# A change to a kernel

A Trainium2 kernel in raw Bass. Each change is traced through the code before it is run; then its result is given, and at the end why.

## The inputs

From the reference program:

~~~python
D_MODEL = 1024
BATCH = 1
SEQ = 512
DEPTH = 2
DEC_BATCH = 8
DEC_SEQ = 8
PAST_LEN = 512
PAGE_SIZE = 128
N_MIXERS = 2
N_NSA_LAYERS = (DEPTH + 1) // 2
N_GDN_LAYERS = DEPTH // 2
NSA_HEAD_DIM = 64
NSA_HEADS = D_MODEL // NSA_HEAD_DIM
NSA_KV_GROUPS = 4
NSA_Q_WIDTH = NSA_HEADS * NSA_HEAD_DIM
NSA_KV_WIDTH = NSA_KV_GROUPS * NSA_HEAD_DIM
NSA_N_KV = 6
NSA_CACHED = 4
NSA_IN = NSA_Q_WIDTH + NSA_N_KV * NSA_KV_WIDTH + 3 * NSA_HEADS
CMP_BLOCK = 32
CMP_STRIDE = 16
SEL_BLOCK = 64
SEL_TOP_N = 8
WINDOW = 512
NSA_Q_BLOCK = 64
FORCE_BONUS = 1e4
REL_BUCKETS = 32
REL_MAX_DIST = 128
GDN_HEAD_K = 128
GDN_HEAD_V = 128
GDN_QK_HEADS = D_MODEL // GDN_HEAD_K
GDN_V_HEADS = 2 * GDN_QK_HEADS
GDN_QK_W = GDN_QK_HEADS * GDN_HEAD_K
GDN_V_W = GDN_V_HEADS * GDN_HEAD_V
GDN_CONV = 4
GDN_CONV_CH = 2 * GDN_QK_W + GDN_V_W
GDN_IN = GDN_CONV_CH + GDN_V_W + 2 * GDN_V_HEADS
GDN_CHUNK = 64
FFN_HIDDEN = 4 * D_MODEL
RMS_EPS = 1e-6
NEG_INF = -1e30
~~~

The reference program's inputs, by name, type and shape:

~~~text
x_prompt: float32 [1, 512, 1024]
x_sample: float32 [8, 8, 1024]
cache_kv: float32 [1, 40, 128, 4, 4, 64]
cache_win: float32 [1, 8, 512, 2, 4, 64]
state_ssm: float32 [1, 8, 16, 128, 128]
state_conv: float32 [1, 8, 3, 4096]
page_table: int32 [8, 4]
rel_bias: float32 [32, 16]
norm_mix: float32 [2, 1024]
norm_ffn: float32 [2, 1024]
norm_final: float32 [1024]
nsa_w_in: float32 [1, 1024, 2608]
nsa_w_out: float32 [1, 1024, 1024]
nsa_cmp_w1: float32 [1, 2, 32, 64, 64]
nsa_cmp_w2: float32 [1, 2, 64, 64]
nsa_cmp_pe: float32 [1, 2, 32, 64]
gdn_w_in: float32 [1, 1024, 6176]
gdn_conv_w: float32 [1, 4, 4096]
gdn_a_log: float32 [1, 16]
gdn_dt_bias: float32 [1, 16]
gdn_norm_w: float32 [1, 128]
gdn_w_out: float32 [1, 2048, 1024]
ffn_w1: float32 [2, 1024, 4096]
ffn_w2: float32 [2, 4096, 1024]
~~~

## The kernel

This version passes the check below. Parts that the changes do not touch are left out, as marked.

~~~python
from contextlib import ExitStack
import numpy as np
import concourse.bass as bass
from concourse import mybir
F32 = mybir.dt.float32
I32 = mybir.dt.int32
ALU = mybir.AluOpType
ACT = mybir.ActivationFunctionType
AX = mybir.AxisListType.X
D = 1024
KD = D // 128
TP = 512
# ... lines 13 to 20 left out
CB, CST = 32, 16
# ... lines 22 to 27 left out
SLOTS = 4
# ... lines 29 to 31 left out
def constants():
# ... lines 33 to 49 left out
    e = CST * np.arange(NC)[None, None, :] + CB - 1
# ... lines 51 to 54 left out
    out["blk_no"] = np.broadcast_to(np.arange(1, 9, dtype=np.float32), (128, 8))
    out["seq_of"] = ((r[:, None] // 8) == np.arange(8)[None, :]).astype(np.float32)
    c0, s0 = np.arange(128) * CST, np.arange(9) * 64
    ov = np.minimum(c0[:, None] + CB, s0[None] + 64) - np.maximum(c0[:, None], s0[None])
    out["overlap"] = np.maximum(ov, 0).astype(np.float32) / CB
# ... lines 60 to 81 left out
def release_semaphores(S, keep=()):
# ... lines 83 to 86 left out
    S.held = kept
class Dense:
    def __init__(self, S, name, weights, kslots):
# ... lines 90 to 93 left out
        self.loaded = [S.sem(f"{name}_w{i}_loaded") for i in range(SLOTS)]
# ... lines 95 to 103 left out
        self.S, self.kslots = S, kslots
# ... lines 105 to 107 left out
def dense_prefetch(sp, S, nxt, prev=None):
    for u in range(SLOTS):
        if prev is not None:
            v = prev.units - SLOTS + (u - prev.units) % SLOTS
# ... lines 112 to 114 left out
def dense_loads(sp, S, d):
# ... lines 116 to 127 left out
    for v in range(SLOTS, min(body, d.units)):
        refill(v, v % SLOTS, chunks_done(v - SLOTS) if d.kslots <= SLOTS else None)
    if iters > 1:
        per = 2 * d.body_groups()
        with sp.Fori(1, iters) as it:
            for v in range(body):
                prev = v - SLOTS
                refill(it * body + v, v % SLOTS, it * per + 2 * (prev // d.kslots + 1))
    for v in range(iters * body, d.units):
        if v >= SLOTS and v >= body:
            refill(v, v % SLOTS, chunks_done(v - SLOTS))
def dense_products(pe, S, d, moving, scaled=None):
# ... lines 140 to 142 left out
    def group(it, g):
        for ks in range(d.kslots):
            v = g * d.kslots + ks
            slot = v % SLOTS
            uses = body // SLOTS
            if isinstance(it, int):
                pe.wait_ge(d.loaded[slot], 16 * (it * uses + v // SLOTS + 1))
            else:
                pe.wait_ge(d.loaded[slot], it * (16 * uses) + 16 * (v // SLOTS + 1))
# ... lines 152 to 176 left out
def dense_chunks(eng, S, d, emit, after=None):
# ... lines 178 to 211 left out
def norm_tensor(pe, S, n):
    for k in range(KD):
        pe.wait_ge(n.squared, k + 1)
        for half in range(2):
            mm = S.nc.tensor.matmul(S.pairs[:, 0, half, :], S.ones[:], S.xn[:, k, half * HT:half * HT + HT],
                                    start=k == 0, stop=k == KD - 1)
    mm.then_inc(n.summed, 1)
def norm_vector(dve, S, n):
    v = S.nc.vector
    dve.wait_ge(n.summed, 1)
    v.tensor_scalar(S.rstd[:, 1].rearrange("p (h t) -> p h t", h=2), S.pairs[:, 0], 1.0 / D, EPS, ALU.mult, ALU.add).then_inc(n.mean, 1)
# ... lines 223 to 228 left out
def setup_stage(S):
    nc = S.nc
    with ExitStack() as ctx:
        sb = lambda name, shape: ctx.enter_context(nc.sbuf_tensor(name, shape, F32))
# ... lines 233 to 235 left out
        loaded, ones_set = S.sem("setup_loaded"), S.sem("ones_set")
# ... lines 237 to 267 left out
        def _(pool):
            nc.gpsimd.memset(S.ones[:], 1.0).then_inc(ones_set, 1)
# ... lines 270 to 282 left out
            pe.wait_ge(n.mean, 1)
            pe.wait_ge(rev_in, 16 * (H + 1))
            for b in range(8):
                nc.tensor.matmul(S.ps[:, b, :], S.c("flip"), toep_rev[:, 512 * b:512 * b + 512], start=True,
                                 stop=True).then_inc(flip_mm, 1)
            pe.wait_ge(flip_free, 2)
            nc.tensor.matmul(S.ps[:, 0, :], S.c("flip8"), rows_rev[:, 0:512], start=True, stop=True)
            nc.tensor.matmul(S.ps[:, 1, 0:TD], S.c("flip8"), rows_rev[:, 512:512 + TD], start=True,
                             stop=True).then_inc(flip_mm, 1)
        @block.vector
        def _(dve):
            dve.wait_ge(line_mm, 1)
            nc.vector.tensor_copy(line[:, 0:512], S.ps[0:16, 0, :]).then_inc(line_sb, 1)
            nc.vector.tensor_copy(line[:, 512:LREV], S.ps[0:16, 1, 0:LREV - 512]).then_inc(line_sb, 1)
            dve.wait_ge(loaded, 80)
            dve.wait_ge(x_in, 16)
            norm_vector(dve, S, n)
            for b in range(8):
                dve.wait_ge(flip_mm, b + 1)
                nc.vector.tensor_copy(S.toep[:, 2 * b:2 * b + 2, :].rearrange("p a b -> p (a b)"),
                                      S.ps[:, b, :]).then_inc(flip_free, 1)
            dve.wait_ge(flip_mm, 9)
            nc.vector.tensor_copy(S.rowb[:, 0:512], S.ps[:, 0, :]).then_inc(flip_free, 1)
            nc.vector.tensor_copy(S.rowb[:, 512:520], S.ps[:, 1, 0:TD]).then_inc(flip_free, 1)
            dve.wait_ge(flip_free, 10)
def nsa_in_stage(S):
    nc = S.nc
    d = S.dense["nsa_in"]
    gates_mm, gates_done = S.sem("gates_mm"), S.sem("gates_done")
    gates_out, kv_out, copied = S.sem("gates_out"), S.sem("kv_out"), S.sem("win_copied")
    gates_back = S.sem("gates_back")
    S.kv_out, S.copied, S.cmp_w1_in = kv_out, copied, S.sem("cmp_w1_in")
    with nc.Block() as block:
        @block.sync
        def _(sp):
            dense_loads(sp, S, d)
            for u in range(SLOTS):
                sp.wait_ge(d.product, 2 * (d.units - SLOTS + (u - d.units) % SLOTS + 1))
                sp.dma_start(S.ring[:, u], S.dram["cmp_w1"][:, 2048 * u:2048 * u + 2048]).then_inc(S.cmp_w1_in, 16)
            sp.wait_ge(d.bank_free, 4 + 20)
            sp.dma_start(S.out["kv"], S.qkv[:, 8:20, :]).then_inc(kv_out, 16)
            sp.wait_ge(gates_done, 2)
            sp.dma_start(S.gate_dram[:], S.gates[0:TS, PT, :]).then_inc(gates_out, 16)
            sp.wait_ge(gates_out, 16)
            a = S.gate_dram[0:1, :]
            for h in range(H):
                sp.dma_start(S.gate_rows[8 * h:8 * h + 8, :].rearrange("p (n b) -> p n b", b=3),
                             bass.AP(a.tensor, 3 * h, [[3 * H, TD], [3 * H * TD, NSEQ], [1, 3]])).then_inc(gates_back, 16)
            sp.wait_ge(gates_back, 16 * H)
        @block.gpsimd
        def _(pool):
            pool.dma_start(S.out["win_old"], S.dram["win_rows"][:, TD:, :]).then_inc(copied, 16)
        @block.scalar
        def _(act):
            dense_chunks(act, S, d, lambda c, ps: nc.scalar.activation(chunk(S.qkv, c), ps, ACT.Copy)
                         .then_inc(d.bank_free, 1))
            act.wait_ge(gates_mm, PT + 1)
            nc.scalar.activation(S.gates[:, 0:PT, :], S.ps[:, 0, 0:PT * 48].rearrange("p (i c) -> p i c", c=48),
                                 ACT.Sigmoid).then_inc(gates_done, 1)
            nc.scalar.activation(S.gates[0:TS, PT, :], S.ps[0:TS, 0, PT * 48:PT * 48 + 48],
                                 ACT.Sigmoid).then_inc(gates_done, 1)
        @block.tensor
        def _(pe):
            dense_products(pe, S, d, lambda k: S.xn[:, k])
            pe.wait_ge(d.bank_free, 4 + 20)
            for i in range(PT + 1):
                w = min(128, T - 128 * i)
                for k in range(KD):
                    mm = nc.tensor.matmul(S.ps[0:w, 0, 48 * i:48 * i + 48], S.xn[:, k, 128 * i:128 * i + w],
                                          S.gatew[:, k, :], start=k == 0, stop=k == KD - 1)
                mm.then_inc(gates_mm, 1)
def compress_stage(S):
    nc = S.nc
    NS = NSEQ + 1
    with ExitStack() as ctx:
        sb = lambda name, shape, dt=F32: ctx.enter_context(nc.sbuf_tensor(name, shape, dt))
        w1 = S.ring[:].rearrange("p s (i c) -> p s i c", c=128).rearrange("p (k a) i c -> p k (a i) c", k=2)
        w2 = sb("cmp_w2", [128, 2, 128])
        pe_rows = sb("cmp_pe", [128, 2, CB])
        raw = [sb("cmp_raw", [128, NS, PAST])[:],
# ... lines 363 to 368 stand in the diff
        prompt_in = S.sem("cmp_prompt_in")
        pe_mm, pe_done = S.sem("cmp_pe_mm"), S.sem("cmp_pe_done")
        first_mm, silu_done = S.sem("cmp_first_mm"), S.sem("cmp_silu_done")
        second_mm, stored = S.sem("cmp_second_mm"), S.sem("cmp_stored")
        def load_pages(eng, queue, u):
            with eng.Fori(0, NSEQ) as n:
                for j in range(queue, NPG, 2):
                    page = eng.value_load(S.pages[0:1, bass.ds(n * NPG + j, 1)], min_val=0, max_val=S.npool - 1)
                    eng.dma_start(raw[u % 2][:, bass.ds(n, 1), PAGE * j:PAGE * j + PAGE],
                                  S.dram["cache_cmp"][u, bass.ds(page, 1)].rearrange("a p t -> p a t")
                                  ).then_inc(raw_in[queue][u % 2], 16)
        block = ctx.enter_context(nc.Block())
        @block.sync
        def _(sp):
            sp.dma_start(S.pages[:], S.dram["pages"]).then_inc(pages_in, 16)
            sp.dma_start(w2[:], S.dram["cmp_w2"]).then_inc(weights_in, 16)
            sp.dma_start(pe_rows[:], S.dram["cmp_pe"]).then_inc(weights_in, 16)
            sp.wait_ge(pages_in, 16)
            for u in range(4):
                if u >= 2:
                    sp.wait_ge(first_mm, u - 1)
                load_pages(sp, 0, u)
            sp.wait_ge(S.kv_out, 16)
            sp.wait_ge(S.copied, 16)
        @block.tensor
# ... lines 394 to 404 stand in the diff
                    nc.tensor.matmul(S.ps[:, 2 + u, 0:NS * NC], w2[:, 0, :], hid[:, u, :], start=True,
                                     stop=True).then_inc(second_mm, 1)
                    return
                if u == 3:
                    pe.wait_ge(stored, 3)
                for n in range(NS):
                    mm = nc.tensor.matmul(S.ps[0:NC, 4 + n // 4, (n % 4) * 128:(n % 4) * 128 + 128],
                                          hid[:, u, n * NC:n * NC + NC], w2[:, 1, :], start=True, stop=True)
                mm.then_inc(second_mm, 1)
            for u in range(4):
                for queue in range(2):
                    pe.wait_ge(raw_in[queue][u % 2], 8 * NSEQ * NPG * (u // 2 + 1))
                pe.wait_ge(prompt_in, u + 1)
                if u >= 2:
                    pe.wait_ge(silu_done, u - 1)
                for i in range(CB):
# ... lines 421 to 426 stand in the diff
        @block.scalar
        def _(act):
# ... lines 429 to 439 stand in the diff
                    load_pages(act, 1, u + 2)
        @block.vector
# ... lines 442 to 449 stand in the diff
                    prompt(u + 2)
                dve.wait_ge(second_mm, u + 1)
                if u < 2:
                    nc.vector.tensor_copy(S.kc[:, :, u, :], S.ps[:, 2 + u, 0:NS * NC].rearrange("p (n c) -> p n c", c=NC)
                                          ).then_inc(stored, 1)
                else:
                    nc.vector.tensor_copy(S.vc[:, :, 128 * (u - 2):128 * (u - 2) + 128],
                                          S.ps[0:NC, 4:7, :].rearrange("p b c -> p (b c)")[:, 0:NS * 128]
                                          .rearrange("p (n c) -> p n c", c=128)).then_inc(stored, 1)
def prompt_attention_stage(S):
    nc = S.nc
    UN = PT * 4
    with ExitStack() as ctx:
        sb = lambda name, shape: ctx.enter_context(nc.sbuf_tensor(name, shape, F32))
        vtok = sb("vtok", [128, 2, PT, 256])
        qz = sb("qz", [128, 2, TP])
        qscale = sb("qscale", [128, 1])
        prob = [sb(f"prob{b}", [128, TP]) for b in range(2)]
        probt = [sb(f"probt{b}", [128, TP]) for b in range(2)]
        nmax = sb("nmax", [128, 2])
        rsum = sb("rsum", [128, PT, 2, 3])
        fac = sb("fac", [128, PT, 2, 3])
        rcp = sb("rcp", [128, PT, 2, 3])
        osc = sb("osc", [128, 6, DH])
        otok = sb("otok", [128, 2, 128])
        cneg = sb("cneg", [128, PT * NC])
        csc = sb("csc", [128, PT, 2, 40])
        cprob = sb("cprob", [128, PT, 2, NC])
        cmax = sb("cmax", [128, PT, 2])
        cprobt = sb("cprobt", [NC, 2, TP])
        sem = S.sem
        vt_mm, vt_out = sem("pa_vt_mm"), sem("pa_vt_out")
        q_in, q_used, consts = sem("pa_q_in"), sem("pa_q_used"), sem("pa_consts")
        score, biased, maxed, exped = sem("pa_score"), sem("pa_biased"), sem("pa_maxed"), sem("pa_exped")
        turned, turned_out, pv = sem("pa_turned"), sem("pa_turned_out"), sem("pa_pv")
        cscore, cstep, cexp, cready = sem("pa_cscore"), sem("pa_cstep"), sem("pa_cexp"), sem("pa_cready")
        cturned, cturned_out, cpv = sem("pa_cturned"), sem("pa_cturned_out"), sem("pa_cpv")
        comb_step, neg_set = sem("pa_comb_step"), sem("pa_neg_set")
        comb, o_tok, o_turned, o_out = sem("pa_comb"), sem("pa_o_tok"), sem("pa_o_turned"), sem("pa_o_out")
        block = ctx.enter_context(nc.Block())
        SB2, TB, OB, CBK, XB = 0, 2, 4, 6, 7
        order = [(i, half, br) for i in range(PT) for half in range(2) for br in range(2)]
        def loop(eng, body):
            with eng.Fori(0, 2) as pair:
                with eng.Fori(0, 4) as hp:
                    body(pair, hp, pair * 4 + hp)
        def width(u):
            return 128 * (order[u][0] + 1)
        @block.gpsimd
        def _(pool):
            nc.gpsimd.memset(qz[:], 0.0).then_inc(consts, 1)
            nc.gpsimd.memset(csc[:], 0.0).then_inc(consts, 1)
            nc.gpsimd.memset(qscale[:], DH ** -0.5).then_inc(consts, 1)
            pool.wait_ge(consts, 3)
            def body(pair, hp, m):
                pool.wait_ge(q_used, m * 2 + 1)
                pool.wait_ge(q_used, m * 2 + 2)
                for half in range(2):
                    p = slice(64 * half, 64 * half + 64)
                    nc.gpsimd.tensor_tensor(qz[p, half, :], S.qkv[p, bass.ds(m, 1), 0:TP].rearrange("p a t -> p (a t)"),
                                            qscale[p, :].broadcast_to([64, TP]), ALU.mult).then_inc(q_in, 1)
            loop(pool, body)
        @block.tensor
        def _(pe):
            pe.sem_inc(q_used, 2)
            pe.sem_inc(turned, 2)
            pe.sem_inc(pv, 2)
            pe.sem_inc(cpv, 1)
            pe.sem_inc(cturned, 1)
            pe.sem_inc(o_turned, 2)
            for br in range(2):
                for i in range(PT):
                    for pr in range(2):
                        mm = nc.tensor.transpose(S.ps[:, (br * PT + i) // 2, (i % 2) * 256 + pr * 128:][:, 0:128],
                                                 S.qkv[:, 14 + 4 * br + pr, 128 * i:128 * i + 128], S.c("ident"))
            mm.then_inc(vt_mm, 1)
            pe.wait_ge(vt_out, 4)
            def body(pair, hp, m):
                def qk(u):
                    i, half, br = order[u]
# ... lines 530 to 603 left out
        def _(act):
# ... lines 605 to 609 left out
            for b in range(4):
                nc.scalar.activation(vtok[:, b // 2, 2 * (b % 2):2 * (b % 2) + 2, :].rearrange("p i c -> p (i c)"),
                                     S.ps[:, b, :], ACT.Copy).then_inc(vt_out, 1)
            def body(pair, hp, m):
                def exp(u):
# ... lines 615 to 619 left out
                    nc.scalar.activation(prob[u % 2][:, 0:width(u)], S.ps[:, SB2 + u % 2, 0:width(u)], ACT.Exp,
                                         bias=nmax[:, u % 2:u % 2 + 1],
                                         accum_out=rsum[:, i, half, 1 + br:2 + br]).then_inc(exped, 1)
                def turned_copy(u):
                    act.wait_ge(turned, m * UN + u + 3)
                    act.wait_ge(pv, m * UN + u + 1)
                    nc.scalar.activation(probt[u % 2][:, 0:width(u)], S.ps[:, TB + u % 2, 0:width(u)],
                                         ACT.Copy).then_inc(turned_out, 1)
# ... lines 628 to 630 left out
                def cmp_turned(half):
# ... lines 632 to 634 left out
                    nc.scalar.activation(cprobt[:, half, :], S.ps[0:NC, CBK, :], ACT.Copy).then_inc(cturned_out, 1)
                def out_copy(i):
                    act.wait_ge(o_turned, m * PT + i + 3)
                    nc.scalar.activation(S.xn[:, bass.ds(m, 1), 128 * i:128 * i + 128].rearrange("p a t -> p (a t)"),
                                         S.ps[:, XB, 128 * (i % 2):128 * (i % 2) + 128], ACT.Copy).then_inc(o_out, 1)
# ... lines 640 to 654 left out
        def _(dve):
# ... lines 656 to 658 left out
            v.tensor_scalar(cneg[:], S.c("cmp_mask"), -NEG, NEG, ALU.mult, ALU.add).then_inc(neg_set, 1)
            dve.wait_ge(neg_set, 1)
            dve.wait_ge(consts, 3)
            mask4 = S.c("cmp_mask").rearrange("p (i c) -> p i c", c=NC).unsqueeze(2).broadcast_to([128, PT, 2, NC])
            neg4 = cneg[:].rearrange("p (i c) -> p i c", c=NC).unsqueeze(2).broadcast_to([128, PT, 2, NC])
            def body(pair, hp, m):
                def bias_max(u):
# ... lines 666 to 671 left out
                    v.tensor_tensor(tail, tail, S.toep[:, bass.ds(pair * 8 + hp + 4 * half, 1), 256 - w:256]
                                    .rearrange("p a x -> p (a x)"), ALU.add).then_inc(biased, 1)
# ... lines 674 to 676 left out
                def cmp_softmax():
# ... lines 678 to 681 left out
                    v.tensor_tensor(sc, pscore, neg4, ALU.add).then_inc(cstep, 1)
                    dve.wait_ge(cstep, c0 + 1)
                    for half in range(2):
                        near = bass.AP(csc, half * 40, [[PT * 2 * 40, 128], [88, PT], [1, 16]])
                        tb = S.toep[:, bass.ds(pair * 8 + hp + 4 * half, 1), 15:256:16].broadcast_to([128, PT, 16])
                        v.tensor_tensor(near, near, tb, ALU.add).then_inc(cstep, 1)
# ... lines 688 to 690 left out
                    v.tensor_tensor(sc, sc, cmax[:].unsqueeze(3).broadcast_to([128, PT, 2, NC]),
                                    ALU.subtract).then_inc(cstep, 1)
                def cmp_mask():
# ... lines 694 to 697 left out
                    v.tensor_reduce(rsum[:, :, :, 0], cprob[:], AX, ALU.add).then_inc(cstep, 1)
                def combine(i):
# ... lines 700 to 711 left out
                    v.tensor_tensor(osc[:], S.ps[:, OB + i % 2, 0:6 * DH].rearrange("p (b d) -> p b d", d=DH),
                                    fac[:, i].rearrange("p h b -> p (h b)").unsqueeze(2).broadcast_to([128, 6, DH]),
# ... lines 714 to 716 left out
                    v.tensor_reduce(otok[:, i % 2, :].rearrange("p (h d) -> p h d", h=2),
                                    osc[:].rearrange("p (h b) d -> p h d b", b=3), AX, ALU.add).then_inc(o_tok, 1)
# ... lines 719 to 729 left out
def decode_attention_stage(S):
    nc = S.nc
    with ExitStack() as ctx:
        sb = lambda name, shape: ctx.enter_context(nc.sbuf_tensor(name, shape, F32))
        sem = S.sem
# ... lines 735 to 766 left out
        def _(sp):
# ... lines 768 to 783 left out
            for u in range(SLOTS):
# ... lines 785 to 788 left out
        def _(pool):
# ... lines 790 to 794 left out
            for half in range(2):
                p = slice(64 * half, 64 * half + 64)
                for pair in range(2):
                    for hp in range(4):
                        r0 = 64 * pair + 32 * half + 8 * hp
                        g.tensor_tensor(qall[p, :, pair, r0:r0 + 8],
                                        S.qkv[p, 4 * pair + hp, TP:T].rearrange("p (n t) -> p n t", t=TD),
                                        qscale[p, :].unsqueeze(2).broadcast_to([64, NSEQ, TD]), ALU.mult).then_inc(q_set, 1)
# ... lines 803 to 898 left out
        def _(act):
            act.wait_ge(vn_mm, 1)
            nc.scalar.activation(vnew[:].rearrange("p r c -> p (r c)"), S.ps[0:TS, XB, :], ACT.Copy).then_inc(vn_out, 1)
# ... lines 902 to 904 left out
            for h in range(2):
                nc.scalar.activation(cprobt[:, 4 * h:4 * h + 4, :].rearrange("p n r -> p (n r)"), S.ps[0:NC, TB + h, :],
                                     ACT.Copy).then_inc(ct_out, 1)
# ... lines 908 to 911 left out
            with act.Fori(0, NSEQ // 2) as it:
                def exp(w):
# ... lines 914 to 916 left out
                    nc.scalar.activation(sc[w % 2][:], sc[w % 2][:], ACT.Exp, bias=nmax[:, w % 2:w % 2 + 1],
                                         accum_out=rsum[:, w:w + 1]).then_inc(prob, 1)
                def copies(w):
                    act.wait_ge(turned, it * 4 + w + 2)
                    act.wait_ge(pv, it * 4 + w + 1)
                    nc.scalar.activation(pt[:], S.ps[:, TB, :], ACT.Copy).then_inc(turned_out, 1)
                    nc.scalar.activation(ptn[:], S.ps[0:TS, TN, 0:128], ACT.Copy).then_inc(turned_out, 1)
                def out_copy(b):
                    act.wait_ge(o_turned, it * 2 + b + 2)
                    for half in range(2):
                        p = slice(64 * half, 64 * half + 64)
                        nc.scalar.activation(
                            S.xn[p, :, bass.ds((it * 2 + b) * TD + TP, TD)].rearrange("p (k h) t -> p k h t", k=2),
                            S.ps[p, XB, 0:128].rearrange("p (k g h t) -> p k g h t", k=2, g=2, h=4)[:, :, half], ACT.Copy).then_inc(o_out, 1)
# ... lines 931 to 939 left out
        def _(dve):
# ... lines 941 to 946 left out
            rowc = S.rowb[:, CB - 1:PAST:CST].unsqueeze(1).broadcast_to([128, NSEQ, NC])
            per_n = lambda k, m: cst[:, k, :].unsqueeze(2).broadcast_to([128, NSEQ, m])
            dve.wait_ge(cs_mm, 1)
            then(v.tensor_tensor(csc[:], S.ps[:, A, 0:256].rearrange("p (n c) -> p n c", n=NSEQ)[:, :, 0:NC], rowc, ALU.add))
# ... lines 951 to 953 left out
            then(v.tensor_reduce(cst[:, 1, :], csc[:], AX, ALU.add))
# ... lines 955 to 960 left out
            blk = S.c("blk_no").unsqueeze(1).broadcast_to([128, NSEQ, 8])
# ... lines 962 to 973 left out
            then(v.tensor_tensor(oc[:], oc[:], S.gate_rows[:].rearrange("p (n b) -> p n b", b=3)[:, :, 0:1]
                                 .broadcast_to([128, NSEQ, DH]), ALU.mult))
# ... lines 976 to 978 left out
            then(v.tensor_tensor(rowb_win[:, 0:8], rowb_win[:, 0:8], S.c("win_mask"), ALU.add))
# ... lines 980 to 982 left out
            with dve.Fori(0, NSEQ // 2) as it:
                def scores(w):
# ... lines 985 to 989 left out
                    v.tensor_tensor(s_[:, 0:PAST], S.ps[:, A + w % 2, :], rowb_win[:] if br else S.rowb[:, 0:PAST],
                                    ALU.add).then_inc(cached, 1)
                    if br == 0:
                        dve.wait_ge(new_score, it * 2 + b + 3)
                    v.tensor_tensor(s_[:, PAST:PAST + TS], S.ps[:, B + b, TS * br:TS * br + TS],
                                    newb[:, bass.ds(n, 1), :].rearrange("p a t -> p (a t)"), ALU.add).then_inc(added, 1)
                    if br == 0:
                        dve.wait_ge(cached, it * 6 + 3 * b + 1)
                        v.tensor_tensor(s_[:, 0:PAST].rearrange("p (b t) -> p b t", t=64),
                                        s_[:, 0:PAST].rearrange("p (b t) -> p b t", t=64),
                                        hit[:, bass.ds(n, 1), :].rearrange("p a b -> p (a b)").unsqueeze(2)
                                        .broadcast_to([128, NBLK, 64]), ALU.add).then_inc(cached, 1)
# ... lines 1002 to 1005 left out
                def combine(b):
# ... lines 1007 to 1013 left out
                    for g in range(4):
                        p = slice(32 * g, 32 * g + 32)
                        v.tensor_tensor(osc[p, 0:2, :], S.ps[p, OB, :].rearrange("p (r c) -> p r c", r=2)[:, :, 64 * g:64 * g + 64],
                                        fac[p, :].unsqueeze(2).broadcast_to([32, 2, DH]), ALU.mult).then_inc(comb_step, 1)
                    dve.wait_ge(comb_step, c0 + 6)
                    v.tensor_tensor(osc[:, 2, :], osc[:, 0, :], osc[:, 1, :], ALU.add).then_inc(comb_step, 1)
                    dve.wait_ge(comb_step, c0 + 7)
                    dve.wait_ge(o_turned, it * 2 + b + 1)
                    v.tensor_tensor(o2[:], osc[:, 2:3, :].broadcast_to([128, 2, DH]),
                                    oc[:, bass.ds(n, 1), :].broadcast_to([128, 2, DH]), ALU.add).then_inc(comb, 1)
# ... lines 1024 to 1028 left out
def add_to_residual(S, d, moving, norm=None, nxt=None, name=""):
    nc = S.nc
    with nc.Block() as block:
# ... lines 1032 to 1040 left out
        def _(dve):
            dense_chunks(dve, S, d, lambda c, ps: nc.vector.tensor_tensor(chunk(S.x, c), chunk(S.x, c), ps, ALU.add)
# ... lines 1043 to 1091 left out
def gdn_gates_stage(S):
# ... lines 1093 to 1095 left out
    with ExitStack() as ctx:
        sb = lambda name, shape: ctx.enter_context(nc.sbuf_tensor(name, shape, F32))
        sem = S.sem
# ... lines 1099 to 1103 left out
        S.gdn_w_in = [sem(f"gdn_w{i}_loaded") for i in range(SLOTS)]
        loaded, ab_mm, sums_mm = sem("gg_loaded"), sem("gg_ab_mm"), sem("gg_sums_mm")
        vec, lut, zeroed = sem("gg_vec"), sem("gg_lut"), sem("gg_zeroed")
        with nc.Block() as block:
            @block.sync
            def _(sp):
                sp.dma_start(abw[:], S.dram["gdn_ab_w"]).then_inc(loaded, 16)
                sp.dma_start(params[:, 0, :], S.dram["gdn_a_log"].broadcast_to([128, GV])).then_inc(loaded, 16)
                sp.dma_start(params[:, 1, :], S.dram["gdn_dt_bias"].broadcast_to([128, GV])).then_inc(loaded, 16)
# ... lines 1113 to 1115 left out
                for u in range(SLOTS):
# ... lines 1117 to 1122 left out
            def _(pe):
# ... lines 1124 to 1134 left out
                for i in range(NT):
# ... lines 1136 to 1140 left out
                    if i < PT:
                        nc.tensor.matmul(S.ps[:, 5, 16 * i:16 * i + 16], S.ones[:], g, start=True, stop=True)
                nc.tensor.matmul(S.ps[:, 6, 0:NSEQ * GV], S.ones[0:TS, :], gseq[:].rearrange("p n h -> p (n h)"),
# ... lines 1144 to 1163 left out
            def _(dve):
# ... lines 1165 to 1171 left out
                tiles = lambda a: a.unsqueeze(1).broadcast_to([128, NT, GV])
# ... lines 1173 to 1176 left out
                then(v.tensor_tensor(w[0][:], ab[:, :, 0:GV], tiles(params[:, 1, :]), ALU.add))
# ... lines 1178 to 1180 left out
                then(v.tensor_scalar(w[1][:], w[1][:], 1.0, None, ALU.add))
                dve.wait_ge(lut, 3)
                then(v.tensor_scalar(w[0][:], w[0][:], 0.0, None, ALU.max))
                then(v.tensor_tensor(w[0][:], w[0][:], w[1][:], ALU.add))
                then(v.tensor_scalar(w[0][:], w[0][:], -1.0, None, ALU.mult))
                then(v.tensor_tensor(S.gdec[:], w[0][:], tiles(params[:, 0, :]), ALU.mult))
                then(v.tensor_tensor(gseq[:], S.gdec[0:TS, PT:PT + 1, :].broadcast_to([TS, NSEQ, GV]),
                                     S.c("seq_of")[0:TS, :].unsqueeze(2).broadcast_to([TS, NSEQ, GV]), ALU.mult))
# ... lines 1189 to 1209 left out
        self.sem = {e: S.sem(f"{name}_{e}") for e in ("pe", "vec", "act")}
# ... lines 1211 to 1223 left out
def seq_total(S, hg, j):
    return S.total_seq[:, :, bass.ds(hg * 4 + j, 1)].broadcast_to([128, NSEQ, 128])
def gdn_stage(S):
# ... lines 1227 to 1230 left out
    with ExitStack() as ctx:
        sb = lambda name, shape: ctx.enter_context(nc.sbuf_tensor(name, shape, F32))
        sem = S.sem
# ... lines 1234 to 1259 left out
        hist_set, act_own, conv_pool, pe_step = (sem(f"gdn_{x}") for x in ("hist_set", "act_own", "pool_own", "pe_step"))
# ... lines 1261 to 1263 left out
        def _(sp):
            with sp.Fori(0, 4) as hg:
# ... lines 1266 to 1268 left out
                for u in range(SLOTS):
# ... lines 1270 to 1286 left out
            for u in range(SLOTS):
# ... lines 1288 to 1306 left out
        def _(pe):
            def tile_products(c, b, i, job, rows, after):
                tok = slice(128 * i, 128 * i + rows)
                bank = lambda k: S.ps[0:rows, 4 * b + k, :]
                if after:
                    wait_step(pe, c, "vec", job, "state")
                    pe.sem_inc(pe_step, 1)
# ... lines 1314 to 1321 left out
            def tile_front(c, b, i, job, levels, rows):
                seq = rows < 128
                def wait(e, job, step):
                    wait_step(pe, c, e, job, step)
                    if seq:
                        pe.sem_inc(pe_step, 1)
# ... lines 1328 to 1340 left out
                done(nc.tensor.matmul(S.ps[:, 4 * b, 0:w], S.ones[0:rows, :], flat(B["tt"], rows),
# ... lines 1342 to 1419 left out
            with pe.Fori(0, 4) as hg:
                def sum_squares(q, pair):
                    pe.wait_ge(square, hg * 4 + q + 1)
                    pe.wait_ge(chunk_out, hg * (2 * NCH) + 2 * (2 + q) + 4)
                    for half in range(2):
                        mm = nc.tensor.matmul(S.pairs[:, pair, half, :], S.ones[:], sq[q][:, half * HT:half * HT + HT],
                                              start=True, stop=True)
                    mm.then_inc(sumsq, 1)
                for u in range(SLOTS):
# ... lines 1429 to 1471 left out
                pe.sem_inc(pe_step, 1)
# ... lines 1473 to 1476 left out
                pe.sem_inc(pe_step, 1)
                for j in range(4):
                    cols = slice(128 * j, 128 * j + 128)
                    pe.wait_ge(zm_k, hg * 4 + j + 1)
                    pe.sem_inc(pe_step, 1)
                    pe.wait_ge(zm_q, hg * 4 + j + 1)
                    pe.sem_inc(pe_step, 1)
# ... lines 1484 to 1491 left out
                pe.sem_inc(pe_step, 1)
# ... lines 1493 to 1496 left out
                for j in range(4):
                    for h in range(2):
                        pe.wait_ge(ue_set, hg * 4 + j + 1)
                        pe.sem_inc(pe_step, 1)
                        if 2 * j + h >= 2:
                            pe.wait_ge(seq_add, hg * 8 + 2 * j + h - 1)
                            pe.sem_inc(pe_step, 1)
# ... lines 1504 to 1507 left out
                    pe.sem_inc(pe_step, 1)
# ... lines 1509 to 1511 left out
                pe.sem_inc(pe_step, 1)
# ... lines 1513 to 1517 left out
        def _(act):
            a_ = nc.scalar
            def tile_front(c, b, i, job, rows):
# ... lines 1521 to 1529 left out
                done(a_.activation(flat(B["t"], rows), S.ps[0:rows, 4 * b + 3, 0:w], ACT.Copy), c, "act")
                yield
                if rows == 128:
                    wait_step(act, c, "pe", job, "kcum")
                    done(a_.activation(B["a"][:].rearrange("p j t -> p (j t)"), S.ps[:, 4 * b + 3, :], ACT.Copy, scale=-1.0),
                         c, "act")
                yield
            def tile_out(c, b, i, job, hg, rows):
# ... lines 1538 to 1547 left out
                done(a_.activation(S.o[:, bass.ds(hg * 4, 4), 128 * i:128 * i + rows],
                                   S.ps[:, 4 * b + 3, 0:4 * rows].rearrange("p (j t) -> p j t", j=4), ACT.Copy,
# ... lines 1550 to 1554 left out
            with act.Fori(0, 4) as hg:
# ... lines 1556 to 1559 left out
                for k in range(NCH + 1):
                    if k in (6, 7):
                        roots((2 * k - 12, 2 * k - 11))
                    if k < NCH:
# ... lines 1564 to 1568 left out
                        a_.activation(pre[:, k, 3:3 + HT], flatp[:, 0, 0:HT], ACT.Copy).then_inc(act_own, 1)
                        a_.activation(pre[:, k, 3 + HT:3 + TP], flatp[:, 1, 0:TP - HT], ACT.Copy).then_inc(chunk_out, 1)
                        a_.activation(pre[:, k, 3 + TP:].rearrange("p (n t) -> p n t", t=TD + 3)[:, :, 3:],
                                      flatp[:, 1, TP - HT:HT].rearrange("p (n t) -> p n t", t=TD), ACT.Copy).then_inc(chunk_out, 1)
# ... lines 1573 to 1597 left out
                for j in range(4):
                    act.wait_ge(zm_used, hg * 4 + j + 1)
                    z = a_.activation(bass.AP(zm, 0, [[NSEQ * 128, 128], [128 + TD, NSEQ], [1, TD]]),
                                      S.ps[:, 3, TS * j:TS * j + TS].rearrange("p (n t) -> p n t", t=TD), ACT.Copy, scale=-1.0)
# ... lines 1602 to 1607 left out
        def _(dve):
            v = nc.vector
            def tile_front(c, b, i, job, hg, levels, rows):
# ... lines 1611 to 1617 left out
                mask = lambda name: S.c(name)[0:rows, 0:rows].unsqueeze(1).broadcast_to([rows, 4, rows])
                incl = mask("incl_seq" if seq else "incl")
                wide_ = lambda a, n: value(a).unsqueeze(2).broadcast_to([rows, 4, n])
# ... lines 1621 to 1631 left out
                kd = S.ps[0:rows, 4 * b + 1, 0:256].rearrange("p (a v) -> p a v", a=2).unsqueeze(2).broadcast_to([rows, 2, 2, 128])
# ... lines 1633 to 1638 left out
                kk = S.ps[0:rows, 4 * b + 2, 0:2 * rows].rearrange("p (a t) -> p a t", a=2).unsqueeze(2).broadcast_to([rows, 2, 2, rows])
                qk = S.ps[0:rows, 4 * b + 2, 2 * rows:4 * rows].rearrange("p (a t) -> p a t", a=2).unsqueeze(2).broadcast_to([rows, 2, 2, rows])
# ... lines 1641 to 1649 left out
                done(v.tensor_tensor(pairs(B["qdec"][:].rearrange("p j t -> p (j t)")[:, 0:w].rearrange("p (j t) -> p j t", j=4)),
                                     qkv[:, 0:2, tok].unsqueeze(2).broadcast_to([128, 2, 2, rows]),
# ... lines 1652 to 1656 left out
                done(v.tensor_tensor(sq_("tt"), sq_("tt"), mask("ident"), ALU.add), c, "vec")
                yield
                for n, lv in enumerate(levels):
# ... lines 1660 to 1665 left out
                    if n + 1 < len(levels):
                        done(v.tensor_tensor(sq_("t"), sq_("t"), bank(1), ALU.add), c, "vec")
                    done(v.tensor_tensor(sq_("tt"), sq_("tt"), bank(2), ALU.add), c, "vec")
                    own(f"it{lv}")
                    yield
            def norm_out(c, b, job, rows):
# ... lines 1672 to 1677 left out
                done(v.tensor_reduce(small[r, b, 0, :], B["kb"][r], AX, ALU.add), c, "vec")
                yield
                own("square_sum")
                done(v.tensor_scalar(small[r, b, 1, :], small[r, b, 0, :], 1.0 / 128, EPS, ALU.mult, ALU.add), c, "vec")
# ... lines 1682 to 1686 left out
                done(v.tensor_tensor(B["kb"][r], S.ps[r, bank, :].rearrange("p (j v) -> p j v", j=4),
                                     small[r, b, 2, :].unsqueeze(2).broadcast_to([r.stop - r.start, 4, 128]), ALU.mult), c, "vec")
                yield
            def tile_back(c, b, i, job, hg):
# ... lines 1691 to 1698 left out
                else:
                    done(v.tensor_tensor(state[:], state[:], S.total[:, i, bass.ds(hg * 4, 4)].unsqueeze(2)
                                         .broadcast_to([128, 4, 128]), ALU.mult), c, "vec")
                wait_step(dve, c, "pe", job, "state")
                wait_step(dve, c, "vec", job, "state_decayed")
                done(v.tensor_tensor(state[:], state[:], bank(2), ALU.add), c, "vec")
            for c in (*C, Q):
                dve.sem_inc(c.sem["vec"], len(c.vec))
            with dve.Fori(0, 4) as hg:
# ... lines 1708 to 1713 left out
                def convolve(k):
# ... lines 1715 to 1720 left out
                    for t in range(1, 4):
                        dve.wait_ge(conv1, hg * (3 * NCH) + 3 * k + t)
                        i = v.scalar_tensor_tensor(out=c_, in0=pre[:, k, t:t + CV], scalar=tap(t), in1=c_,
                                                   op0=ALU.mult, op1=ALU.add)
                        i.then_inc(conv1 if t < 3 else conv, 1)
                def guard(q, pair):
                    dve.wait_ge(sumsq, hg * 4 + q + 1)
                    v.tensor_scalar(halves(S.rstd[:, q % 2]), S.pairs[:, pair], 1e-6, None, ALU.add).then_inc(mean, 1)
# ... lines 1729 to 1775 left out
                def by_sequence(j):
                    dve.wait_ge(ue_used, hg * 4 + j + 1)
                    v.tensor_tensor(ue[j % 2], B["u"][0:TS, j:j + 1, :].broadcast_to([TS, NSEQ, 128]),
                                    S.c("seq_of")[0:TS, :].unsqueeze(2).broadcast_to([TS, NSEQ, 128]), ALU.mult).then_inc(ue_set, 1)
                by_sequence(0)
                for j in range(4):
# ... lines 1782 to 1786 left out
                    for h in range(2):
                        dve.wait_ge(seq_mm, hg * 8 + 2 * j + h + 1)
                        part = seq_state[:, j, 4 * h:4 * h + 4, :]
                        v.tensor_tensor(part, part, S.ps[:, 6 + h, :].rearrange("p (n v) -> p n v", n=4),
                                        ALU.add).then_inc(seq_add, 1)
# ... lines 1792 to 1828 left out
def build(nc, dram, out):
    S = Tiles()
    S.nc, S.dram, S.out = nc, dram, out
    with ExitStack() as ctx:
        S.held = []
        S.sem = lambda name: new_semaphore(S, name)
        sb = lambda name, shape, dt=F32: ctx.enter_context(nc.sbuf_tensor(name, shape, dt))
        S.ps = ctx.enter_context(nc.psum_tensor("ps", [128, 8, 512], F32))
        S.pairs = S.ps[:].rearrange("p (a b) c -> p a b c", b=2)[:, :, :, 0:HT]
        S.x = sb("x", [128, KD, T])
        S.xn = sb("xn", [128, KD, T])
        S.ring = sb("ring", [128, SLOTS, 8 * 256])
        S.rstd = sb("rstd", [128, 2, T])
        S.ones = sb("ones", [128, 128])
        S.cst = sb("cst", [128, dram["cst"].shape[1]])
        S.c = lambda name: S.cst[:, CCOL[name][0]:CCOL[name][1]]
        S.normw = sb("normw", [128, 5 * KD])
        S.line_dram = nc.dram_tensor("line_scratch", [H, LREV], F32)
        S.gate_dram = nc.dram_tensor("gate_scratch", [TS, 3 * H], F32)
        S.dense = DenseStages(S, {"nsa_in": 1, "nsa_out": 1, "up0": 1, "down0": 4, "gdn_z": 1, "gdn_out": 2,
                                  "up1": 1, "down1": 4})
# ... lines 1850 to 1894 left out
def inputs_on_device(v):
# ... lines 1896 to 1922 left out
    w1 = v["nsa_cmp_w1"][0].transpose(2, 0, 1, 3)
    bd = np.zeros((2, DH, 2, CB, 2, DH), np.float32)
    w2 = v["nsa_cmp_w2"][0].transpose(1, 0, 2)
    bd2 = np.zeros((2, DH, 2, 2, DH), np.float32)
    for g in range(2):
        bd[g, :, :, :, g, :] = w1
        bd2[g, :, :, g, :] = w2
    a["cmp_w1"] = bd.reshape(128, 2 * CB * 128)
# ... lines 1931 to 1959 left out
def kernel(**inputs):
# ... lines 1961 to 1964 left out
    dram = {k: nc.dram_tensor(f"in_{k}", a.shape, mybir.dt.from_np(a.dtype), kind="ExternalInput").ap() for k, a in arrays.items()}
    out = {k: nc.dram_tensor(f"out_{k}", s, F32, kind="ExternalOutput").ap() for k, s in OUTS.items()}
# ... lines 1967 to 1986 left out
~~~

## The check

Each version is built for the chip and then run in the instruction-level simulator with its race detector on. The run must end, and the outputs must be finite and agree with the reference within bounds. A version can fail by a data race, a semaphore race, a deadlock, NaN or inf, wrong values, a read of memory that it has not written, or a refusal by the build. The simulator fills memory that was never written with NaN and refuses most reads of bytes that still belong to an earlier tile. The race detector takes semaphore waits and drains, with what follows from them, as order. Queue order serves between TensorE's matmuls and transposes, except in the row-tile case below; on another engine it does not order a compute instruction's write after an earlier compute instruction's read, whatever the distance. It also counts as data races, when nothing orders them, two engines on one PSUM bank and 32-partition quadrant, reads included; two matmuls from different row tiles of one tiling mode into one bank and quadrant; and two Pool instructions in which different Q7 cores both read or both write the same 16 partitions, the cores being counted from each operand's start partition. A wait on an engine's compute instruction covers its earlier compute instructions. Most reads of SBUF or PSUM bytes last written under another tensor's name are refused, padding included.

## Change 1, to the kernel above

~~~diff
--- before.py
+++ after.py
@@ -363,6 +363,8 @@
                S.xn[:].rearrange("p k t -> p (k t)").rearrange("p (n t) -> p n t", n=NS)]
         hid = sb("cmp_hid", [128, 4, NS * NC])
         bias = sb("cmp_bias", [128, 2])
+        prod, prod_sum = sb("cmp_prod", [128, CB, 128]), sb("cmp_prod_sum", [128, 2, 128])
+        pe_step, pe_prod = S.sem("cmp_pe_step"), S.sem("cmp_pe_prod")
         weights_in = S.sem("cmp_weights_in")
         pages_in = S.sem("cmp_pages_in")
         raw_in = [[S.sem(f"cmp_raw_in_{q}{b}") for b in range(2)] for q in ("sp", "act")]
@@ -394,11 +396,10 @@
         def _(pe):
             pe.wait_ge(weights_in, 32)
             pe.wait_ge(S.cmp_w1_in, 16 * SLOTS)
-            for kind in range(2):
-                for i in range(CB):
-                    mm = nc.tensor.matmul(S.ps[:, 7, kind:kind + 1], w1[:, kind, i, :], pe_rows[:, kind, i:i + 1],
-                                          start=i == 0, stop=i == CB - 1)
-            mm.then_inc(pe_mm, 1)
+            def bias_sum(kind):
+                pe.wait_ge(pe_prod, kind + 1)
+                nc.tensor.matmul(S.ps[:, 7, kind:kind + 1], prod_sum[:, kind, :], S.ones[:, 0:1], start=True,
+                                 stop=True).then_inc(pe_mm, 1)
             def second(u):
                 pe.wait_ge(silu_done, u + 1)
                 if u < 2:
@@ -421,6 +422,8 @@
                     mm = nc.tensor.matmul(S.ps[:, u % 2, 0:NS * NC], w1[:, u // 2, i, :],
                                           raw[u % 2][:, :, i:i + CST * (NC - 1) + 1:CST], start=i == 0, stop=i == CB - 1)
                 mm.then_inc(first_mm, 1)
+                if u < 2:
+                    bias_sum(u)
                 if u:
                     second(u - 1)
             second(3)
@@ -429,11 +432,12 @@
             act.wait_ge(pages_in, 16)
             load_pages(act, 1, 0)
             load_pages(act, 1, 1)
-            act.wait_ge(pe_mm, 1)
-            nc.scalar.activation(bias[:], S.ps[:, 7, 0:2], ACT.Copy).then_inc(pe_done, 1)
-            act.wait_ge(pe_done, 1)
             for u in range(4):
                 act.wait_ge(first_mm, u + 1)
+                if u in (0, 2):
+                    act.wait_ge(pe_mm, u // 2 + 1)
+                    nc.scalar.activation(bias[:, u // 2:u // 2 + 1], S.ps[:, 7, u // 2:u // 2 + 1], ACT.Copy).then_inc(pe_done, 1)
+                    act.wait_ge(pe_done, u // 2 + 1)
                 nc.scalar.activation(hid[:, u, :], S.ps[:, u % 2, 0:NS * NC], ACT.Silu,
                                      bias=bias[:, u // 2:u // 2 + 1]).then_inc(silu_done, 1)
                 if u < 2:
@@ -442,8 +446,24 @@
         def _(dve):
             def prompt(u):
                 nc.vector.tensor_copy(raw[u % 2][:, NSEQ, :], S.qkv[:, 8 + u, 0:TP]).then_inc(prompt_in, 1)
+            def position_bias(kind):
+                p0 = 6 * kind
+                nc.vector.tensor_tensor(prod[:], w1[:, kind], pe_rows[:, kind, :].unsqueeze(2)
+                                        .broadcast_to([128, CB, 128]), ALU.mult).then_inc(pe_step, 1)
+                n = CB
+                for k in range(5):
+                    n //= 2
+                    dve.wait_ge(pe_step, p0 + k + 1)
+                    to = prod[:, 0:n] if n > 1 else prod_sum[:, kind:kind + 1]
+                    nc.vector.tensor_tensor(to, prod[:, 0:n], prod[:, n:2 * n], ALU.add).then_inc(pe_step, 1)
+                dve.wait_ge(pe_step, p0 + 6)
+                dve.sem_inc(pe_prod, 1)
             prompt(0)
             prompt(1)
+            dve.wait_ge(weights_in, 32)
+            dve.wait_ge(S.cmp_w1_in, 16 * SLOTS)
+            position_bias(0)
+            position_bias(1)
             for u in range(4):
                 if u < 2:
                     dve.wait_ge(first_mm, u + 1)
~~~

### Trace

1. The hunks in order.
 - Hunk 1 adds SBUF tensors `prod` [128, 32, 128] and `prod_sum` [128, 2, 128], and semaphores `pe_step`, `pe_prod`.
 - Hunk 2 (TensorE) removes 64 one-column matmuls into bank 7, columns 0 and 1, with one `pe_mm` increment. `bias_sum(kind)` replaces them: a wait on `pe_prod`, one matmul into bank 7 column `kind`, and a `pe_mm` increment.
 - Hunk 3 (TensorE) calls `bias_sum(u)` for u = 0, 1 after the `first_mm` increment and before `second(u - 1)`.
 - Hunk 4 (ScalarE) removes the single read of bank 7 columns 0:2 before the loop. One column is now read at u = 0 and the other at u = 2, into `bias`, with `pe_done` at 1 and 2.
 - Hunk 5 (VectorE) adds `position_bias` and its two calls, preceded by waits on `weights_in` and `cmp_w1_in`.

2. New names and space. `prod` takes 32·128·4 = 16384 bytes per partition and `prod_sum` 1024. The full SBUF total cannot be formed, since many allocations are left out. The multiply writes all of `prod[:]` before any sum reads it, and `prod_sum[:, kind]` is written by the last addition before the matmul reads it, both under their own names. No unwritten read is found here.

3. Is the arithmetic right? `w1` is `S.ring` viewed as [128, 2, 32, 128], so `w1[:, kind]` is [128, 32, 128]. `pe_rows[:, kind, :]` is [128, 32], broadcast to the same shape. The product over (p, i, c) is summed over i by the tree, with n = 16, 8, 4, 2, 1. At n = 1 `to` is `prod_sum[:, kind:kind+1]`, shape [128, 1, 128], matching `prod[:, 0:1]` and `prod[:, 1:2]`. The matmul computes `prod_sum[:, kind, :].T @ ones[:, 0:1]`, a [128, 1] result summed over partitions. This equals the removed 32-matmul sum up to rounding.

4. Do the VectorE instructions have their waits? For kind 0 the multiply brings `pe_step` to 1. The trip k = 0 waits for 1 and raises it to 2; k = 2 waits for 3 and raises it to 4; k = 4 waits for 5 and raises it to 6. The closing wait is for 6, and then `dve.sem_inc(pe_prod, 1)`. For kind 1, p0 = 6: the multiply overwrites `prod` after the wait for 6 has covered kind 0's last read. It makes 7, and the final wait is 12. Each tree step writes onto its own first input at the same addresses, with the second input disjoint. The Trainium skill's VectorE page warns that program order alone does not make a same-engine read after write safe; each dependent step here has a completion wait.

5. Is `pe_prod` a false completion signal? The PSUM page warns about an increment on a sequencer instruction trailing an engine instruction. Here `dve.wait_ge(pe_step, p0 + 6)` stands immediately before it, and the instruction-attached increments feed that wait. TensorE's `pe.wait_ge(pe_prod, kind + 1)` therefore covers `prod_sum`.

6. Do the VectorE reads of `w1` and `pe_rows` wait for their loads? `dve.wait_ge(weights_in, 32)` covers both weight DMAs of 16. `dve.wait_ge(S.cmp_w1_in, 16 * SLOTS)` wants 64, the full sum of four DMAs. Operands all start at partition 0 and lie in SBUF in fp32, so no operand rule is broken.

7. Can the waits form a cycle? TensorE at u = 0 needs `raw_in` and `prompt_in` 1, then `pe_prod` 1. VectorE supplies `prompt_in` 1 and 2 and `pe_prod` without waiting on TensorE in this stage. ScalarE issues both page loads before waiting for `first_mm` 1 and `pe_mm` 1. The sync queue's later loads wait on `first_mm` 1 and 2, which do not depend on the loads they gate. No cycle appears.

8. What went away with the removed ScalarE read? Previously one read followed `act.wait_ge(pe_mm, 1)`, after both columns were finished, and TensorE never touched bank 7 again in this stage. Now the writes and reads of bank 7 interleave:
 - TensorE u = 0: `bias_sum(0)` writes column 0, `pe_mm` = 1.
 - ScalarE u = 0: waits `first_mm` 1, `pe_mm` 1, then reads `S.ps[:, 7, 0:1]`.
 - TensorE u = 1: first matmuls into bank 1, then `bias_sum(1)` writes `S.ps[:, 7, 1:2]`.
 Does anything order that second write after ScalarE's read of column 0?

9. TensorE's waits between the two `bias_sum` calls, at u = 1: `raw_in[0][1]` and `raw_in[1][1]` at 8·NSEQ·NPG, `prompt_in` at 2, then `pe_prod` at 2. `raw_in[1][1]` comes from `load_pages(act, 1, 1)`, which ScalarE issues before its bank 7 read. `raw_in[0][1]` comes from the sync queue at u = 1, which has no wait. `prompt_in` 2 and `pe_prod` 2 come from VectorE before its loop, with no wait on ScalarE.

10. Could a `silu_done` wait help? `if u >= 2: pe.wait_ge(silu_done, u - 1)` does not apply at u = 1. `second(0)` waits for `silu_done` 1, which would follow the ScalarE read, but it is called after `bias_sum(u)`: the lines are `if u < 2: bias_sum(u)` and then `if u: second(u - 1)`. TensorE never waits on `pe_done`. So the write at u = 1 and the read at u = 0 are unordered.

11. Do different columns save it? Both accesses cover partitions 0 to 127 of bank 7. The Trainium skill's PSUM page states that a TensorE write and a ScalarE read in one bank and quadrant collide even at disjoint columns. The check counts the pair as a data race. The `start=True` of the second matmul clears bits and not data, so column 0's value is not lost that way.

12. Remaining places. At u = 2 ScalarE waits for `pe_mm` 2 and reads column 1; TensorE's later work uses banks 0, 1, 2 to 6, so that read meets nothing in bank 7. The write to `bias[:, 1:2]` is disjoint from the column that the earlier Silu instructions read. `pe_done` at 1 and 2 orders each bias before use.

13. Weighing: values, counts and the progress of waits hold. The one fault is the unordered pair in bank 7, TensorE's `bias_sum(1)` against ScalarE's copy at u = 0. No wait separates them on any schedule, although physical overlap depends on timing. The forecast is a data race reported on that PSUM bank.

Verdict before the run: it fails with a data race (chance of passing: 6 in 100).

### Result

The version failed with a data race.

~~~text
PsumBankConflict: PSUM bank conflict (core 0): PE WRITE(ps) and the earlier Activation READ(ps) both use PSUM bank 7, partitions 0-31, and nothing orders them: the earlier instruction is Activation instruction #64 and engine PE is only synchronized with Activation instructions through #31.
Prior Instruction I-1234 : ACT Activation wait:S[cmp_pe_mm]>=1 out=[dt.float32@cmp_bias_set:[[2, 128], [1, 1]]] in=[dt.float32@ps_set+3584:[[4096, 128], [1, 1]], 0, 1, 0] func=ActivationFunctionType.Copy  update:S[cmp_pe_done]++1
Current Instruction I-1001 :  PE Matmult wait:S[cmp_pe_prod]>=2 out=[dt.float32@ps_set+3585:[[4096, 128], [1, 1]]] in=[dt.float32@ones_set:[[128, 128], [1, 1]], dt.float32@cmp_prod_sum_set+128:[[256, 128], [1, 128]]] start_tensor_calc=True stop_tensor_calc=True tile_size=(128, 128) tile_position=(0, 0)  update:S[cmp_pe_mm]++1
~~~

## Trying a fix

Steps 8 to 11 found this fault: I-1001 is `bias_sum(1)`, waiting only for `cmp_pe_prod` 2, and I-1234 is ScalarE's column 0 copy, Activation #64, while PE is synchronized through #31. TensorE must wait for that copy's `pe_done`.

~~~diff
--- before.py
+++ after.py
@@ -399,4 +399,6 @@
             def bias_sum(kind):
                 pe.wait_ge(pe_prod, kind + 1)
+                if kind:
+                    pe.wait_ge(pe_done, kind)
                 nc.tensor.matmul(S.ps[:, 7, kind:kind + 1], prod_sum[:, kind, :], S.ones[:, 0:1], start=True,
                                  stop=True).then_inc(pe_mm, 1)
~~~

The wait for `pe_done` 1 puts the column 1 matmul after the column 0 copy. That copy needs only `first_mm` 1 and `pe_mm` 1, both raised at u = 0, so no cycle forms. The second `pe_done` increment needs `pe_mm` 2 and thus follows the new wait. No space is added. The remaining risk is a second fault in left-out lines that this race hid, which seems small beside the otherwise sound counts. Chance of passing: 93 in 100.

The patched version passed the check.

The run confirms that the `pe_done` wait orders the pair and reveals no second fault; the patched version was not run on a chip. It cures the fault and gives up only the freedom to run `bias_sum(1)` before or during the copy. "must wait" is too strong: calling `second(0)` first would also serve. "needs only `first_mm` 1 and `pe_mm` 1" omits `act.wait_ge(pages_in, 16)`, passed earlier and independent of TensorE.

## Why change 1 failed

The rule is in the check's text and the Trainium skill's PSUM page: two engines on one bank and quadrant, with nothing to keep their accesses apart, can collide, reads included, even at disjoint columns. The earlier kernel kept it by reading both columns in one copy after the last bank 7 matmul of the stage.

On a chip the page reports `PSUM_COLLISION` and mostly wrong reads when such accesses overlap; with u = 1's 32 first matmuls in between, whether these two overlap depends on timing (not run).

The trace in hindsight. Steps 9 and 10 decided it, and both hold: no wait at u = 1 reaches ScalarE's read, and `second(u - 1)` comes too late.

Step 4 has one false sentence: "Each tree step writes onto its own first input at the same addresses". That holds for n = 16, 8, 4 and 2; at n = 1 `to` is `prod_sum[:, kind:kind+1]`, as step 3 itself had said. The ordering found there still holds.

The patched version keeps the product tree, its counts and its waits, and adds only the `pe_done` wait. Its pass supports steps 3 to 7 and 12 in the simulator. Step 2 formed no SBUF total, since allocations are left out; the patched version has the same tensors and was built.

To carry over. When a single read of a PSUM bank is split so that matmuls into that bank alternate with another engine's reads in the same 32-partition quadrant, check that each later matmul is ordered after the earlier read's completion, and each read after the completion of the matmul before it, even at a different column.
